# A change to a kernel

A Trainium2 kernel in raw Bass. Each change is traced through the code before it is run; then its result is given, and at the end why.

## The inputs

From the reference program:

~~~python
D_MODEL = 1024
BATCH = 1
SEQ = 1024
DEPTH = 1
N_MEM = 256
D_MIX = D_MODEL
D_A = D_MIX // 4
D_B = D_MIX // 4
D_C = D_MIX // 2
H_A = 4
H_B = 4
H_C = 4
DH_A = D_A // H_A
DH_B = D_B // H_B
DH_C = D_C // H_C
CHUNK = 128
CONV_B = 31
CONV_C = 4
CONV_F = 3
N_XHEADS = 4
DH_X = D_MODEL // N_XHEADS
D_FF = ((8 * D_MODEL // 3 + 255) // 256) * 256
D_IN = 2 * D_A + 2 * D_B + 2 * D_C + 2 * H_C
RMS_EPS = 1e-6
LN_EPS = 1e-5
CHUNK_2 = 64
D_MIX_2 = D_MODEL
SWA_HEAD_DIM = 64
SWA_HEADS = (D_MIX_2 // 2) // SWA_HEAD_DIM
SWA_KV_HEADS = 2
SWA_WIDTH = SWA_HEADS * SWA_HEAD_DIM
SWA_KV_WIDTH = SWA_KV_HEADS * SWA_HEAD_DIM
WINDOW = 128
WINDOW_CHUNKS = WINDOW // CHUNK_2
HGRN_HEAD_DIM = 128
HGRN_WIDTH = D_MIX_2 - SWA_WIDTH
HGRN_HEADS = HGRN_WIDTH // HGRN_HEAD_DIM
IN_SIZES = (SWA_WIDTH, SWA_KV_WIDTH, SWA_KV_WIDTH,
            HGRN_WIDTH, HGRN_WIDTH, HGRN_WIDTH, HGRN_WIDTH)
D_IN_2 = sum(IN_SIZES)
IN_SPLITS = [int(v) for v in np.cumsum(IN_SIZES)[:-1]]
def setup_inputs(seed=0):
    out = dict(first_inputs(seed))
    for name, value in second_inputs(seed + 1).items():
        if name != "x":
            out[name + "_2"] = value
    return out
def setup_inputs(seed=0):
    import zlib
    import numpy as np
    out = dict(_drawn_inputs(seed))
    spreads = {}
    factors = {'b_igate': 42.587,
     'ln_a_g': 8.0,
     'ln_a_b': 8.0,
     'conv_b_b': 2.668,
     'gn_b_g': 5.74,
     'gn_b_b': 4.96,
     'conv_c_b': 2.8,
     'hn_c_g': 5.831,
     'skip_c': 8.0,
     'norm_x_g': 8.0,
     'norm_mem_g': 8.0,
     'norm_ffn_g': 3.353,
     'conv_f_b': 4.245,
     'sinks_2': 64.0,
     'hgrn_lb_2': 6.256}
    for name, (base, spread) in spreads.items():
        noise = np.random.default_rng([zlib.crc32(name.encode()), seed]).standard_normal(out[name].shape)
        drawn = base * np.exp(spread * noise) if base else spread * noise
        out[name] = __import__('jax').numpy.asarray(drawn.astype(out[name].dtype))
    for name, factor in factors.items():
        out[name] = (out[name] * factor).astype(out[name].dtype)
    return out
~~~

## The kernel

This version passes the check below. Parts that the changes do not touch are left out, as marked.

~~~python
from contextlib import ExitStack
import numpy as np
import concourse.bass as bass
from concourse import mybir
F32 = mybir.dt.float32
F32R = mybir.dt.float32r
U32 = mybir.dt.uint32
ACT = mybir.ActivationFunctionType
ALU = mybir.AluOpType
AX = mybir.AxisListType.X
P = 128
T = 1024
D = 1024
KT = D // P
HALF = 512
CH = 128
NCH = T // CH
# ... lines 18 to 20 left out
NH = 4
# ... lines 22 to 29 left out
BLOCK0, PROD0 = {}, {}
# ... lines 31 to 62 left out
        self.eng, self.sem, self.n, self.turn = eng, sem, 0, 0
    def link(self, ins):
        ins.then_inc(self.sem, 1)
        self.n += 1
        self.eng.wait_ge(self.sem, self.turn + self.n)
    def enter(self, i, first, per):
        self.turn, self.start, self.per = (i - first) * per, self.n, per
    def leave(self, trips):
        assert self.n - self.start == self.per, self.n - self.start
        self.n, self.turn = self.start + trips * self.per, 0
def program(nc, ap):
    ctx = ExitStack()
    with ctx:
        semaphores = {}
        def s(name):
            if name not in semaphores:
                semaphores[name] = ctx.enter_context(nc.semaphore(name))
            return semaphores[name]
# ... lines 81 to 101 left out
        act_hi = place("act_hi", [P, KT, T], F32R)
        act_lo = place("act_lo", [P, KT, T], F32R)
# ... lines 104 to 106 left out
        W = place("work", [P, FT, T])
        TMP = place("tmp", [P, 4, T])
        rstd = place("rstd", [P, T])
        cst = place("cst", [P, NKEPT])
        phase = place("phase", [P, 512])
        cols = place("cols", [P, NCOLS])
        small = place("small", [P, 64])
        epsc = place("epsc", [P, 4])
# ... lines 115 to 120 left out
        hi_as_f32 = act_hi[:, :, :].bitcast(F32)
        lo_free = place("lo_free", [P, 4, T], over="act_lo", offset=4 * T)
        hi_free = place("hi_free", [P, 4, T], over="act_hi", offset=4 * T)
        G = ctx.enter_context(nc.psum_tensor("products", [P, 2, T], F32))
        N = ctx.enter_context(nc.psum_tensor("others", [P, 2, T], F32))
# ... lines 126 to 131 left out
        def col(name, k):
            return cols[:, COL[name] + k:COL[name] + k + 1]
        Wc = W[:, :, :].rearrange("p k (c t) -> p k c t", t=CH)
# ... lines 135 to 137 left out
        Tc = TMP[:, :, :].rearrange("p k (c t) -> p k c t", t=CH)
        flat = W[:, :, :].rearrange("p k t -> p (k t)")
        tflat = TMP[:, :, :].rearrange("p k t -> p (k t)")
        sq = [TMP[:, 0, :], TMP[:, 1, :]]
        ssum, root = TMP[:, 2, :], TMP[:, 3, :]
        ident, ones, blk = const("ident"), const("ones"), const("blk")
# ... lines 144 to 147 left out
        heads = lambda v: v.rearrange("p (h t) -> p h t", h=NH)
        xcs, xvs, qT, qw, kT, kw, Wt, Pm = (heads(ml(n)) for n in range(8))
        winter, emm, Et, dn = (heads(ml(8 + n)) for n in range(4))
        vt = ml(12, 2).rearrange("p (h t) -> p h t", h=NH)
        Cst = ml(14, 2).rearrange("p (h t) -> p h t", h=NH)
        sel = phase[:, :].rearrange("p (h t) -> p h t", h=NH)
# ... lines 154 to 157 left out
        Gf = G[:, :, :].rearrange("p a t -> p (a t)")
        Nf = N[:, :, :].rearrange("p a t -> p (a t)")
        Gb = [heads(Gf[:, 512 * n:512 * n + 512]) for n in range(4)]
        Nb = [heads(Nf[:, 512 * n:512 * n + 512]) for n in range(4)]
        z2_tile = [20, 21, 16, 17, 18, 19, 4, 5, 6, 7, 0, 1, 2, 3, 8, 9, 10, 11, 12, 13, 14, 15]
        z2_slots = [G[:, 0, :], G[:, 1, :], N[:, 1, :]] + [G[:, (n + 1) % 2, :] for n in range(3, 22)]
        sw_prob = [TMP[:, 0, :], TMP[:, 1, :]]
        sw_pT = TMP[:, 2, :]
# ... lines 166 to 183 stand in the diff
        std_slots = [N[:, 0, :], N[:, 1, :], G[:, 0, :], G[:, 1, :]]
        mix_jobs = [(ones, 256, [W[:, 10, :], W[:, 11, :]]), (blk, 64, [W[:, 2, :]]), (blk, 64, [W[:, 3, :]])]
        hn_jobs = [(ones, P, [W[:, 4 + n, :]]) for n in range(4)]
        gm_tokens = hi_free[:, 2:4, :].rearrange("p a t -> p (a t)")
        block = ctx.enter_context(nc.Block())
        @block.sync
        def _(sp):
# ... lines 191 to 210 left out
        def _(pool):
# ... lines 212 to 214 left out
            def split(b, turn, slot, low_only=False):
                if low_only:
                    pool.wait_ge(s("kv_high"), low_only(b) + 1)
                else:
                    pool.wait_ge(s(f"weights_loaded{slot}"), 16 * (turn + 1))
# ... lines 220 to 224 left out
                pool.tensor_tensor(w_lo[:, slot, :], w_raw[:, slot, :], w_hi[:, slot, :].bitcast(F32),
                                   ALU.subtract).then_inc(s("weights_split"), 1)
# ... lines 227 to 249 left out
            for k in range(KT):
                pool.wait_ge(s("px_y"), k + 1)
                pool.tensor_tensor(W[:, k, :], W[:, k, :], W[:, 8 + k, :], ALU.add).then_inc(s("px_h"), 1)
            split_blocks(BLOCK0["ffn2"] + 2, NBLOCKS)
            for k in range(1, KT, 2):
                pool.wait_ge(s("pf_y"), k + 1)
                pool.tensor_tensor(W[:, k, :], W[:, k, :], W[:, 8 + k, :], ALU.add).then_inc(s("pf_h_odd"), 1)
        @block.tensor
        def _(pe):
# ... lines 259 to 293 left out
            def gemm(name, n, ready, hi=act_hi, lo=act_lo, width=T, after_two=None, beside=None):
                b, p = BLOCK0[name], PROD0[name]
                peel = 2 + n % 2
                for j in range(peel):
                    project(b + j, p + j, (b + j) % 2, G[:, (p + j) % 2, :], hi, lo, width, ready if j == 0 else None,
                            beside if j == 0 else None)
                    if j == 1 and after_two:
                        after_two()
                with pe.Fori(peel, n, 2) as i:
                    for j in range(2):
                        project(i + (b + j), i + (p + j), (b + peel + j) % 2, G[:, (p + peel + j) % 2, :], hi, lo, width)
# ... lines 305 to 413 left out
            def memory_sums(x):
                def run():
                    pe.wait_ge(s(x + "_mem_sq"), 1)
                    for k in range(KT):
                        last = pe.matmul(N[:, 1, 0:MEM], ones, flat[:, 12 * T + k * MEM:12 * T + (k + 1) * MEM],
                                         start=(k == 0), stop=(k == KT - 1))
                    last.then_inc(s(x + "_mem_sums"), 1)
                return run
            def cross(x):
# ... lines 423 to 425 left out
                def scores(c, slot):
                    pe.wait_ge(s("xa_q_staged"), c + 1 + XA0[x])
                    for h in range(NH):
                        for k in range(2):
                            last = pe.matmul(score_slots[slot][:, MEM * h:MEM * (h + 1)], qs[slot][:, 2 * h + k, :],
                                             keys[:, 2 * h + k, :], start=(k == 0), stop=(k == 1))
                    last.then_inc(s("xa_scores"), 1)
# ... lines 433 to 488 left out
            def total(out, tile):
# ... lines 490 to 492 left out
                last.then_inc(s("fin_totals"), 1)
            def window_scores(u):
                i = u // 4
                pe.wait_ge(s("evacuated"), PROD0["z2"] + 3 + i)
# ... lines 497 to 510 left out
            def window_turn(u):
                pe.wait_ge(s("sw_probs"), u + 1)
                if u:
                    pe.wait_ge(s("sw_out"), u)
# ... lines 515 to 518 left out
                last.then_inc(s("sw_turned"), 1)
            def window_values(u):
# ... lines 521 to 530 left out
                last.then_inc(s("sw_pv"), 1)
            def turn_values():
                pe.wait_ge(s("evacuated"), PROD0["z2"] + 3)
                for c in range(NCH):
                    last = pe.transpose(sw_turn[:, c * CH:(c + 1) * CH], W[:, 21, c * CH:(c + 1) * CH], ident)
                last.then_inc(s("sw_v_turned"), 1)
            def z2():
                b, p = BLOCK0["z2"], PROD0["z2"]
                def beside(n):
                    def run(k):
                        if k == 1 and n == 3:
                            turn_values()
                        if k == 2 and n < 19:
                            window_scores(n - 3)
                        if k == 4 and 4 <= n < 20:
# ... lines 546 to 551 stand in the diff
                    project(b + n, p + n, (b + n) % 2, z2_slots[n], act_hi, act_lo, T, "z2" if n == 0 else None,
                            beside(n) if n >= 3 else None, free=free)
                    if n == 1:
                        pe.wait_ge(s("evacuated"), p)
                        pe.wait_ge(s("fin_sum"), KT)
                        total(N[:, 0, :], fin_sum)
                    if n == 2:
# ... lines 559 to 620 stand in the diff
                                          [(s("cb_done"), 2), (s("evacuated"), PROD0["out1"])]])
            gmlp()
            mlstm()
            pe.wait_ge(s("ml_kept"), NCH + 1)
            standardize("hn", hn_jobs, [[(s("ml_h"), NCH + 1)]] * 4)
            pe.wait_ge(s("std_root"), STD0["hn"][0] + 1)
            gemm("out1", 8, lambda k: (s("y1_lo"), max(4, k + 1)), after_two=memory_sums("1"))
            def attention(x):
                gemm("k" + x, 8, "m" + x, m_hi, m_lo, MEM)
                value_gemm("v" + x)
                gemm("q" + x, 8, "q" + x, after_two=norm_sums("q" + x))
                cross(x)
                pe.wait_ge(s("xa_o_lo"), NCH + 1 + XA0[x])
                gemm("xo" + x, 8, None)
            attention("1")
            ffn("ffn1")
            z2()
# ... lines 638 to 651 stand in the diff
            ffn("ffn2")
            norm_sums("pf")()
        @block.scalar
        def _(act):
            chain = Chain(act, s("act_chain"))
            def apart():
                act.wait_ge(s("consts"), 32)
            def squares(name, src, ready, before_last=None):
                for k in range(KT):
# ... lines 661 to 665 left out
                    act.activation(sq[k % 2], src(k), ACT.Square).then_inc(s("squares"), 1)
            def roots(name):
                act.wait_ge(*norm("token_sums", name, 1, 1))
                chain.link(act.activation(root, N[:, 0, :], ACT.Ln, bias=epsc[:, 0:1], scale=1.0 / D))
                act.activation(rstd[:, :], root, ACT.Exp, scale=-0.5).then_inc(s("roots"), 1)
            def weights_high(x, n):
# ... lines 672 to 674 left out
                act.activation(w_hi[:, b % 2, :], w_raw[:, b % 2, :], ACT.Copy).then_inc(s("kv_high"), 1)
            def split_high(name, src, gain, ready=None, beside=None):
                for k in range(KT):
# ... lines 678 to 681 left out
                    act.activation(act_hi[:, k, :], src(k), ACT.Identity, scale=col(gain, k)).then_inc(s("operand_hi"), 1)
            def standardize(name, jobs):
                job0, done = STD0[name]
                for t in range(sum(len(tiles) for _, _, tiles in jobs)):
                    act.wait_ge(s("std_centred"), done + t + 1)
                    tile = [tile for _, _, tiles in jobs for tile in tiles][t]
                    act.activation(hi_free[:, t, :], tile, ACT.Square).then_inc(s("std_sq"), 1)
# ... lines 689 to 691 left out
                for n in range(len(jobs)):
                    act.activation(lo_free[:, n, :], lo_free[:, n, :], ACT.Exp, scale=-0.5).then_inc(s("std_root"), 1)
# ... lines 694 to 707 left out
            for k in range(KT):
                act.wait_ge(s(f"x_in{k}"), 16)
                act.activation(act_hi[:, k, :], W[:, k, :], ACT.Identity, scale=col("mix1", k)).then_inc(s("operand_hi"), 1)
                if k >= 2:
                    act.wait_ge(*norm("squares_summed", "z1", k - 1))
                act.activation(sq[k % 2], W[:, k, :], ACT.Square).then_inc(s("squares"), 1)
# ... lines 714 to 719 left out
            act.activation(rowE[0:NH, :], rowE[0:NH, :], ACT.Ln, bias=1.0).then_inc(s("row_log"), 1)
            for n in range(2):
                act.wait_ge(s("evacuated"), E0 + 4 + n)
# ... lines 723 to 726 left out
            for n in range(4):
                act.wait_ge(s("evacuated"), E0 + 10 + n)
# ... lines 729 to 794 left out
            def cross(x):
# ... lines 796 to 808 left out
                def chunk(c, slot, ahead=3):
                    act.wait_ge(s("xa_turned"), c + 1 + XA0[x])
                    act.activation(pT, N[:, 1, :], ACT.Copy).then_inc(s("xa_pT"), 1)
# ... lines 812 to 819 left out
                act.wait_ge(s("evacuated"), PROD0["xo" + x])
# ... lines 821 to 829 left out
            def ffn(name, two_tile_function):
                def hidden(c):
# ... lines 832 to 840 left out
                    for j in range(2):
                        act.wait_ge(s("ff_hidden"), 2 * c + j + 1 + FF0[name])
                        act.activation(g_hi[:, j, :], W[:, 16 + j, :], ACT.Copy).then_inc(s("ff_g_hi"), 1)
# ... lines 844 to 864 left out
            for k in range(KT):
                act.wait_ge(s("evacuated"), PROD0["z2"] - KT + k + 1)
                act.activation(act_hi[:, k, :], W[:, k, :], ACT.Identity, scale=fold[:, k:k + 1]).then_inc(s("operand_hi"), 1)
                act.activation(fin_sq(k), W[:, k, :], ACT.Square).then_inc(s("fin_squares"), 1)
                load(ap["parked"][:, k, :], W[:, k, :], "parked")
            load(phase[:, :], ap["consts"][:, CST["hg_reset"]:CST["hg_reset"] + 512], "phase2_in")
            def window_exponentials(u):
                o = 20 * (u % 2)
                act.wait_ge(s("sw_negmax"), u + 1)
                for n in range(4):
                    act.activation(sw_prob[u % 2][:, n * 256:(n + 1) * 256], sw_prob[u % 2][:, n * 256:(n + 1) * 256], ACT.Exp,
                                   bias=small[:, o + 8 + n:o + 9 + n], accum_out=small[:, o + 12 + n:o + 13 + n])
                act.activation(small[:, o + 16:o + 20], small[:, o + 4:o + 8], ACT.Exp).then_inc(s("sw_exps"), 1)
            def turned_probs(u):
                act.wait_ge(s("sw_turned"), u + 1)
                if u:
                    act.wait_ge(s("sw_pv"), u)
                act.activation(sw_pT, sw_turn, ACT.Copy).then_inc(s("sw_pT"), 1)
            def window_out(u):
                act.wait_ge(s("sw_pv"), u + 1)
                at = slice((u % 4) * 256, (u % 4) * 256 + 256)
# ... lines 886 to 892 stand in the diff
            chain.link(act.activation(fin_root, N[:, 0, :], ACT.Ln, bias=epsc[:, 2:3], scale=1.0 / D))
            act.activation(z2_scale, fin_root, ACT.Exp, scale=-0.5).then_inc(s("fin_roots"), 1)
            act.wait_ge(s("lb_diff"), 1)
            act.activation(small[:, 48:52], small[:, 48:52], ACT.Exp).then_inc(s("lb_exp"), 1)
            act.wait_ge(s("fin_totals"), 2)
            act.wait_ge(s("fin_roots"), 1)
            chain.link(act.activation(fin_root, N[:, 0, :], ACT.Ln, bias=epsc[:, 0:1], scale=1.0 / D))
            act.activation(fin_root, fin_root, ACT.Exp, scale=-0.5).then_inc(s("fin_roots"), 1)
            act.wait_ge(s("fin_roots"), 2)
            load(parked_scale, fin_root, "scale_out")
# ... lines 903 to 970 stand in the diff
            def post(name, nxt, gain, src_done, before_last=None, beside=None):
                squares(name, y_tile, src_done, before_last)
                roots(name)
                for k in range(KT):
                    if beside:
                        beside(k)
                    act.wait_ge(s(name + "_h"), k + 1)
                    act.activation(act_hi[:, k, :], W[:, k, :], ACT.Identity, scale=col(gain, k)).then_inc(s("operand_hi"), 1)
                    if k >= 2:
                        act.wait_ge(*norm("squares_summed", nxt, k - 1))
                    act.activation(sq[k % 2], W[:, k, :], ACT.Square).then_inc(s("squares"), 1)
# ... lines 982 to 1001 left out
        def _(dve):
            chain = Chain(dve, s("dve_chain"))
# ... lines 1004 to 1009 left out
            def sums(name, k):
                dve.wait_ge(*norm("squares", name, k + 1))
                if k:
                    dve.wait_ge(*norm("squares_summed", name, k))
                    dve.tensor_tensor(ssum, ssum, sq[k % 2], ALU.add).then_inc(s("squares_summed"), 1)
# ... lines 1015 to 1018 left out
            def split_low(name, k, src, gain):
                dve.wait_ge(*operand_count("operand_hi", name, k + 1))
                dve.scalar_tensor_tensor(act_lo[:, k, :], src(k), col(gain, k), hi_as_f32[:, k, :], ALU.mult,
                                         ALU.subtract).then_inc(s("operand_lo"), 1)
            def low(name, k, tile, hi_count):
                dve.wait_ge(s(name + "_hi"), hi_count)
                dve.tensor_tensor(act_lo[:, k, :], tile, hi_as_f32[:, k, :], ALU.subtract).then_inc(s(name + "_lo"), 1)
# ... lines 1026 to 1045 left out
            dve.memset(epsc[:, 0:1], RMS_EPS).then_inc(s("eps"), 1)
            dve.memset(epsc[:, 1:2], LN_EPS).then_inc(s("eps"), 1)
# ... lines 1048 to 1272 left out
                        dve.tensor_tensor(TMP[:, j, :], ff_slots[j], rstd[:, :], ALU.mult).then_inc(s("evacuated"), 1)
# ... lines 1274 to 1300 left out
                        dve.tensor_tensor(target(o), target(o), ff_slots[o % 4], ALU.add).then_inc(s("evacuated"), 1)
# ... lines 1302 to 1314 left out
                    dve.tensor_tensor(target(o), target(o), ff_slots[o % 4], ALU.add).then_inc(s("evacuated"), 1)
# ... lines 1316 to 1357 left out
            def z2_low(k):
                dve.wait_ge(*operand_count("operand_hi", "z2", k + 1))
                dve.scalar_tensor_tensor(act_lo[:, k, :], W[:, k, :], fold[:, k:k + 1], hi_as_f32[:, k, :], ALU.mult,
                                         ALU.subtract).then_inc(s("operand_lo"), 1)
            dve.wait_ge(s("fold"), 4)
            for o in range(KT):
                dve.wait_ge(s("product_quarters"), 4 * (BLOCK0["z2"] - 2) + o + 1)
                dve.tensor_tensor(W[:, o, :], W[:, o, :], ff_slots[o % 4], ALU.add).then_inc(s("evacuated"), 1)
# ... lines 1366 to 1376 left out
            for k in range(1, KT):
                if k > 1:
                    dve.wait_ge(s("fin_sum1"), k - 1)
                dve.tensor_tensor(fin_sq(0), fin_sq(0), fin_sq(k), ALU.add).then_inc(s("fin_sum1"), 1)
# ... lines 1381 to 1387 left out
            def window_largest(u):
# ... lines 1389 to 1392 left out
                if u >= 2:
                    dve.wait_ge(s("sw_turned"), u - 1)
# ... lines 1395 to 1400 left out
                link(dve.scalar_tensor_tensor(split3(pr), split3(sw_score), 0.125,
                                              mask.rearrange("p (a m) -> p a m", a=1).to_broadcast(shape), ALU.mult, ALU.min))
                link(dve.tensor_reduce(of(0), pr.rearrange("p (j m) -> p j m", m=256), AX, ALU.max))
                link(dve.tensor_tensor(of(0), of(0), sinks, ALU.max))
                link(dve.tensor_tensor(of(4), sinks, of(0), ALU.subtract))
                dve.tensor_scalar(of(8), of(0), -1.0, None, ALU.mult).then_inc(s("sw_negmax"), 1)
            def window_probs(u):
                o = 20 * (u % 2)
                of = lambda n: small[:, o + n:o + n + 4]
                dve.wait_ge(s("sw_exps"), u + 1)
                link(dve.tensor_tensor(of(12), of(12), of(16), ALU.add))
                link(dve.reciprocal(of(12), of(12)))
                pr = sw_prob[u % 2].rearrange("p (j m) -> p j m", m=256)
                dve.tensor_tensor(pr, pr, of(12).rearrange("p (j m) -> p j m", m=1).to_broadcast([P, 4, 256]), ALU.mult)\
                   .then_inc(s("sw_probs"), 1)
            def z2_out(n):
# ... lines 1417 to 1428 stand in the diff
                z2_out(n)
            for n in range(3, 19):
# ... lines 1431 to 1463 stand in the diff
                q_, f_, o = Wc[:, 0:4, c, :], Wc[:, 4:8, c, :], c % 2
                dve.wait_ge(s("hg_exp"), 4 * c + 3)
                dve.scalar_tensor_tensor(hg_K2[o], f_, 1.0, hg_K2[o], ALU.subtract, ALU.mult, reverse0=True).then_inc(s("hg_k2"), 1)
                dve.scalar_tensor_tensor(hg_Q1[o], q_, qscale, hg_Q1[o], ALU.mult, ALU.mult).then_inc(s("hg_qk"), 1)
                dve.scalar_tensor_tensor(hg_K1[o], f_, 1.0, hg_K1[o], ALU.subtract, ALU.mult, reverse0=True).then_inc(s("hg_qk"), 1)
                dve.wait_ge(s("hg_exp"), 4 * c + 4)
                link(dve.tensor_copy(hg_decay(c), parts(hg_Q2[o])[:, :, 63:64]))
                dve.scalar_tensor_tensor(hg_Q2[o], q_, qscale, hg_Q2[o], ALU.mult, ALU.mult).then_inc(s("hg_qk"), 1)
            def masked(c):
                dve.wait_ge(s("hg_scores"), c + 1)
# ... lines 1474 to 1525 stand in the diff
            def post(name, nxt, post_gain, gain, loaded=None, beside=None):
                have_rstd(name)
                for k in range(KT):
                    if loaded:
                        dve.wait_ge(*loaded(k))
                    link(dve.scalar_tensor_tensor(root, W[:, 8 + k, :], col(post_gain, k), rstd[:, :], ALU.mult, ALU.mult))
                    dve.tensor_tensor(W[:, k, :], W[:, k, :], root, ALU.add).then_inc(s(name + "_h"), 1)
# ... lines 1533 to 1541 left out
            to_tiles("out2", "pm", y_tile, False, None, lambda: memory("2"), residual)
# ... lines 1543 to 1563 left out
            for k in range(KT):
                normalised("pf", k, "post_ffn")
                if k % 2 == 0:
                    dve.wait_ge(s("pf_y"), k + 1)
                    dve.tensor_tensor(W[:, k, :], W[:, k, :], W[:, 8 + k, :], ALU.add).then_inc(s("pf_h"), 1)
# ... lines 1569 to 1657 left out
~~~

## The check

Each version is built for the chip and then run in the instruction-level simulator with its race detector on. The run must end, and the outputs must be finite and agree with the reference within bounds. A version can fail by a data race, a semaphore race, a deadlock, NaN or inf, wrong values, a read of memory that it has not written, or a refusal by the build. The simulator fills memory that was never written with NaN and refuses most reads of bytes that still belong to an earlier tile. The race detector takes semaphore waits and drains, with what follows from them, as order. Queue order serves between TensorE's matmuls and transposes, except in the row-tile case below; on another engine it does not order a compute instruction's write after an earlier compute instruction's read, whatever the distance. It also counts as data races, when nothing orders them, two engines on one PSUM bank and 32-partition quadrant, reads included; two matmuls from different row tiles of one tiling mode into one bank and quadrant; and two Pool instructions in which different Q7 cores both read or both write the same 16 partitions, the cores being counted from each operand's start partition. A wait on an engine's compute instruction covers its earlier compute instructions. Most reads of SBUF or PSUM bytes last written under another tensor's name are refused, padding included.

## Change 1, to the kernel above

~~~diff
--- before.py
+++ after.py
@@ -166,18 +166,25 @@
         sw_score, sw_turn = N[:, 0, :], N[:, 1, :]
         def unit_chunks(u):
             return (1, 0) if u % 4 == 0 else (2 * (u % 4), 2 * (u % 4) + 1)
-        hh = hi_free.rearrange("p k t -> p (k t)")
+        z2_dst = lambda n: TMP[:, (3, 0, 1, 2)[n - 18], :] if n >= 18 else W[:, z2_tile[n], :]
+        hh = lo_free.rearrange("p k t -> p (k t)")
         late = W[:, 20:22, :].rearrange("p k t -> p (k t)")
         pair_of = lambda v, n: [heads(v[:, 512 * (n + o):512 * (n + o) + 512]) for o in range(2)]
-        hg_Q1, hg_K1, hg_K2, hg_Q2 = (pair_of(hh, 2 * n) for n in range(4))
+        hg_Q1, hg_K1, hg_K2, hg_Q2 = ([heads(late[:, 512 * n:512 * n + 512]), heads(hh[:, 512 * n:512 * n + 512])] for n in range(4))
         hg_vtok, hg_k2tok = pair_of(rstd[:, :], 0)
-        hg_D1, hg_S = pair_of(late, 0)
-        hg_AT = heads(late[:, 1024:1536])
-        hg_squared = lo_free.rearrange("p k (c t) -> p k c t", t=CH)
-        hg_out = [Gb[3], Nb[0]]
-        hg_b = lambda c: heads(tflat[:, 512 * c:512 * c + 512])
-        hg_b_of = lambda h: tflat.rearrange("p (c h t) -> p c h t", h=NH, t=CH)[:, :, h, :]
+        hg_D1, hg_S = pair_of(hh, 4)
+        hg_AT = heads(hh[:, 3072:3584])
+        hg_cums = W[:, 12:16, :].rearrange("p k t -> p (k t)")
+        hg_b = lambda c: heads(hg_cums[:, 512 * c:512 * c + 512])
+        hg_b_of = lambda h: hg_cums.rearrange("p (c h t) -> p c h t", h=NH, t=CH)[:, :, h, :]
+        hg_sums = hg_cums
+        hg_sum = lambda c: hg_sums[:, 512 * c:512 * c + 512]
+        hg_gate = lambda c, h: TMP[:, (3, 0, 1, 2)[h], c * CH:(c + 1) * CH]
+        hg_turn_v, hg_turn_k, hg_score, hg_out = Nb[0], Nb[1], Nb[2], [Nb[3], Gb[0]]
+        hg_new = [Gb[2], Gb[3]]
+        hg_norm = Gf[:, 512:1024]
         hg_decay = lambda c: small[:, 8 * (c % 3):8 * (c % 3) + 8].rearrange("p (h t) -> p h t", t=1)
+        hg_batches = [(0, 4), (4, 6), (6, 8)]
         parked_scale = nc.dram_tensor("parked_scale", (P, T), F32, kind="Internal").ap()
         fin_sq = lambda k: W[:, 8 + k, :]
         z2_scale, fin_sum, fin_root = rstd[:, :], TMP[:, 3, :], TMP[:, 3, :]
@@ -546,6 +553,9 @@
                             window_turn(n - 4)
                         if k == 6 and 4 <= n < 20:
                             window_values(n - 4)
+                        if k == 4 and n == 21:
+                            hgrn_turn(0)
+                            hgrn_scores(0)
                     return run
                 for n in range(22):
                     free = p - 3 + n if n < 3 else p + n - 2 if n < 5 else p + n - 1
@@ -559,62 +569,69 @@
                         pe.wait_ge(s("fin_roots"), 1)
                         pe.wait_ge(s("fin_sum1"), KT - 1)
                         total(N[:, 0, :], fin_sq(0))
+            def hgrn_turn(c):
+                pe.wait_ge(s("hg_k2"), c + 1)
+                if c:
+                    pe.wait_ge(s("hg_tokens"), 2 * c)
+                else:
+                    pe.wait_ge(s("sw_out"), 16)
+                for h in range(NH):
+                    pe.transpose(hg_turn_v[:, h, :], Wc[:, 8 + h, c, :], ident)
+                for h in range(NH):
+                    last = pe.transpose(hg_turn_k[:, h, :], hg_K2[c % 2][:, h, :], ident)
+                last.then_inc(s("hg_turned"), 1)
+            def hgrn_scores(c):
+                pe.wait_ge(s("hg_qk"), 3 * c + 2)
+                if c:
+                    pe.wait_ge(s("hg_masked"), c)
+                for h in range(NH):
+                    last = pe.matmul(hg_score[:, h, :], hg_K1[c % 2][:, h, :], hg_Q1[c % 2][:, h, :], start=True, stop=True)
+                last.then_inc(s("hg_scores"), 1)
             def mixer2():
-                pe.wait_ge(s("evacuated"), PROD0["out2"])
-                pe.wait_ge(s("hg_init"), 2)
-                def turn(c):
-                    pe.wait_ge(s("hg_k2"), c + 1)
-                    if c:
-                        pe.wait_ge(s("hg_tokens"), 2 * c)
-                    for h in range(NH):
-                        pe.transpose(Gb[1][:, h, :], Wc[:, 8 + h, c, :], ident)
-                    for h in range(NH):
-                        last = pe.transpose(Gb[2][:, h, :], hg_K2[c % 2][:, h, :], ident)
-                    last.then_inc(s("hg_turned"), 1)
-                def scores(c):
-                    pe.wait_ge(s("hg_qk"), 3 * c + 2)
-                    if c:
-                        pe.wait_ge(s("hg_masked"), c)
-                    for h in range(NH):
-                        last = pe.matmul(Gb[0][:, h, :], hg_K1[c % 2][:, h, :], hg_Q1[c % 2][:, h, :], start=True, stop=True)
-                    last.then_inc(s("hg_scores"), 1)
-                def intra(c):
-                    pe.wait_ge(s("hg_masked"), c + 1)
+                def updates(c):
                     pe.wait_ge(s("hg_tokens"), 2 * c + 2)
-                    if c >= 2:
-                        pe.wait_ge(s("hg_gated"), c - 1)
-                        pe.wait_ge(s("hg_squares"), c - 1)
-                    for h in range(NH):
-                        last = pe.matmul(hg_out[c % 2][:, h, :], hg_vtok[:, h, :], hg_AT[:, h, :], start=(h == 0), stop=False,
-                                         skip_group_check=True)
-                    last.then_inc(s("hg_intra"), 1)
-                def updates(c):
                     if c:
                         pe.wait_ge(s("hg_S"), 2 * c)
                     for h in range(NH):
                         for sub in range(2 if c + 1 < NCH else 1):
                             r = slice(64 * sub, 64 * sub + 64)
-                            last = pe.matmul(Nb[2 + sub][:, h, :], hg_k2tok[r, h, :], hg_vtok[r, h, :], start=True, stop=True)
+                            last = pe.matmul(hg_new[sub][:, h, :], hg_k2tok[r, h, :], hg_vtok[r, h, :], start=True, stop=True)
                     last.then_inc(s("hg_update"), 1)
                 def inter(c, sub):
                     pe.wait_ge(s("hg_qk"), 3 * c + 3)
-                    if c or sub:
-                        pe.wait_ge(s("hg_S"), 2 * c + sub)
+                    pe.wait_ge(s("hg_S"), 2 * c + sub)
                     r = slice(64 * sub, 64 * sub + 64)
                     for h in range(NH):
-                        last = pe.matmul(hg_out[c % 2][:, h, r], hg_S[:, h, :], hg_Q2[c % 2][:, h, r], start=False,
-                                         stop=(sub == 1 and h == 3), skip_group_check=True)
+                        last = pe.matmul(hg_out[c % 2][:, h, r], hg_S[:, h, :], hg_Q2[c % 2][:, h, r],
+                                         start=(sub == 0 and h == 0), stop=(sub == 1 and h == 3), skip_group_check=True)
                     last.then_inc(s("hg_inter"), 1)
-                turn(0)
-                scores(0)
+                def intra(c):
+                    pe.wait_ge(s("hg_masked"), c + 1)
+                    pe.wait_ge(s("hg_tokens"), 2 * c + 2)
+                    for h in range(NH):
+                        last = pe.matmul(hg_out[c % 2][:, h, :], hg_vtok[:, h, :], hg_AT[:, h, :], start=(c == 0 and h == 0),
+                                         stop=False, skip_group_check=True)
+                    last.then_inc(s("hg_intra"), 1)
+                def square_sums(c):
+                    pe.wait_ge(s("hg_squares"), c + 1)
+                    if c:
+                        pe.wait_ge(s("hg_summed"), c)
+                    pe.matmul(hg_norm, ones, hg_sum(c), start=True, stop=True).then_inc(s("hr_sums"), 1)
+                pe.wait_ge(s("evacuated"), PROD0["out2"])
                 for c in range(NCH):
+                    if c:
+                        if c >= 2:
+                            pe.wait_ge(s("hg_gated"), c - 1)
+                        inter(c, 0)
+                    updates(c)
                     intra(c)
-                    updates(c)
-                    inter(c, 0)
+                    inter(c, 1)
                     if c + 1 < NCH:
-                        turn(c + 1)
-                        scores(c + 1)
-                    inter(c, 1)
+                        hgrn_turn(c + 1)
+                        hgrn_scores(c + 1)
+                    if c:
+                        square_sums(c - 1)
+                square_sums(NCH - 1)
             pe.wait_ge(s("consts"), 32)
             gemm("z1", 17, "z1", beside=lambda k: square_sum("z1", k))
             standardize("mix", mix_jobs, [[(s("gelus"), 4)], [(s("cb_done"), 1)],
@@ -638,14 +655,8 @@
             mixer2()
             pe.wait_ge(s("sw_o_lo"), 4)
             pe.wait_ge(s("hg_gated"), NCH)
-            pe.wait_ge(s("hg_squares"), NCH)
-            for n in range(4):
-                for h in range(2):
-                    c = slice(h * HALF, (h + 1) * HALF)
-                    last = pe.matmul(std_slots[n][:, c], ones, lo_free[:, n, c], start=True, stop=True)
-                last.then_inc(s("hr_sums"), 1)
-            pe.wait_ge(s("hr_root"), 1)
-            gemm("out2", 8, lambda k: (s("y2_lo"), max(1, k - 3)), after_two=memory_sums("2"))
+            gemm("out2", 8, lambda k: (s("y2_lo"), NH * (len(hg_batches) - 1) + k - 3) if k > 3 else (s("sw_o_lo"), 4),
+                 after_two=memory_sums("2"))
             norm_sums("pm")()
             attention("2")
             norm_sums("px")()
@@ -886,7 +897,7 @@
                 act.activation(W[:, 16 + u // 4, at], sw_turn[:, 0:256], ACT.Copy).then_inc(s("sw_out"), 1)
             def z2_function(n):
                 if n >= 0 and z2_tile[n] // 4 in (0, 1, 3):
-                    tile = W[:, z2_tile[n], :]
+                    tile = z2_dst(n)
                     act.wait_ge(s("evacuated"), PROD0["z2"] + n + 1)
                     act.activation(tile, tile, ACT.Sigmoid if z2_tile[n] // 4 == 1 else ACT.Silu).then_inc(s("z2_act"), 1)
             act.wait_ge(s("fin_totals"), 1)
@@ -903,68 +914,93 @@
             act.wait_ge(s("sw_v_turned"), 1)
             act.activation(W[:, 21, :], sw_turn, ACT.Copy).then_inc(s("sw_v"), 1)
             window_exponentials(0)
+            def logs(h):
+                act.wait_ge(s("hg_f"), h + 1)
+                act.activation(hg_b_of(h), W[:, 4 + h, :].rearrange("p (c t) -> p c t", t=CH), ACT.Ln).then_inc(s("hg_log"), 1)
             for n in range(4, 20):
                 z2_function(n - 1 if n > 6 else -1)
+                if n == 12:
+                    act.wait_ge(s("fin_totals"), 2)
+                    for h in range(NH):
+                        logs(h)
                 turned_probs(n - 4)
                 if n < 19:
                     window_exponentials(n - 3)
                 window_out(n - 4)
             z2_function(19)
-            act.wait_ge(s("hg_f"), 4)
-            act.wait_ge(s("scale_out"), 16)
-            for h in range(NH):
-                act.activation(hg_b_of(h), W[:, 4 + h, :].rearrange("p (c t) -> p c t", t=CH), ACT.Ln).then_inc(s("hg_log"), 1)
-            z2_function(20)
-            z2_function(21)
-            act.wait_ge(s("evacuated"), PROD0["out2"])
             def exponentials(c):
                 act.wait_ge(s("hg_d"), 2 * c + 1)
                 if c >= 2:
                     act.wait_ge(s("hg_scores"), c - 1)
-                act.activation(hg_Q1[c % 2], hg_D1, ACT.Exp).then_inc(s("hg_exp"), 1)
-                act.activation(hg_K1[c % 2], hg_D1, ACT.Exp, scale=-1.0).then_inc(s("hg_exp"), 1)
+                act.activation(hg_K1[c % 2], hg_D1 if c else hg_Q1[0], ACT.Exp, scale=-1.0).then_inc(s("hg_exp"), 1)
+                act.activation(hg_Q1[c % 2], hg_D1 if c else hg_Q1[0], ACT.Exp).then_inc(s("hg_exp"), 1)
                 act.wait_ge(s("hg_d"), 2 * c + 2)
                 act.activation(hg_K2[c % 2], hg_K2[c % 2], ACT.Exp).then_inc(s("hg_exp"), 1)
                 if c >= 2:
-                    act.wait_ge(s("hg_inter"), 2 * c - 2)
+                    act.wait_ge(s("hg_inter"), 2 * c - 3)
                 act.activation(hg_Q2[c % 2], hg_b(c), ACT.Exp).then_inc(s("hg_exp"), 1)
             def tokens(c):
                 act.wait_ge(s("hg_turned"), c + 1)
                 if c:
                     act.wait_ge(s("hg_update"), c)
-                act.activation(hg_vtok, Gb[1], ACT.Copy).then_inc(s("hg_tokens"), 1)
-                act.activation(hg_k2tok, Gb[2], ACT.Copy).then_inc(s("hg_tokens"), 1)
+                    act.wait_ge(s("hg_intra"), c)
+                else:
+                    act.wait_ge(s("evacuated"), PROD0["out2"])
+                act.activation(hg_vtok, hg_turn_v, ACT.Copy).then_inc(s("hg_tokens"), 1)
+                act.activation(hg_k2tok, hg_turn_k, ACT.Copy).then_inc(s("hg_tokens"), 1)
             def squared(c):
-                act.wait_ge(s("hg_inter"), 2 * c + 2)
-                act.activation(hg_squared[:, :, c, :], hg_out[c % 2], ACT.Square).then_inc(s("hg_squares"), 1)
+                act.wait_ge(s("hg_inter"), 2 * c + 1)
+                act.activation(heads(hg_sum(c)), hg_out[c % 2], ACT.Square).then_inc(s("hg_squares"), 1)
+            def summed(c):
+                act.wait_ge(s("hr_sums"), c + 1)
+                act.activation(hg_sum(c), hg_norm, ACT.Copy).then_inc(s("hg_summed"), 1)
+            def head_roots(n):
+                a, b = hg_batches[n]
+                act.wait_ge(s("hg_summed"), b)
+                part = hg_sums[:, 512 * a:512 * b]
+                chain.link(act.activation(part, part, ACT.Ln, bias=epsc[:, 0:1], scale=1.0 / P))
+                act.activation(part, part, ACT.Exp, scale=-0.5).then_inc(s("hr_root"), 1)
+            def recurrent_high(n):
+                a, b = hg_batches[n]
+                t = slice(a * CH, b * CH)
+                act.wait_ge(s("hr_y"), b)
+                for h in range(NH):
+                    act.activation(act_hi[:, 4 + h, t], W[:, h, t], ACT.Copy).then_inc(s("y2_hi"), 1)
             def attention_high(n):
                 act.activation(act_hi[:, n, :], W[:, 16 + n, :], ACT.Copy).then_inc(s("sw_o_hi"), 1)
             exponentials(0)
+            z2_function(20)
+            z2_function(21)
+            act.wait_ge(s("evacuated"), PROD0["out2"])
+            tokens(0)
             exponentials(1)
-            tokens(0)
             for c in range(NCH):
                 if c:
                     squared(c - 1)
                 if c + 1 < NCH:
                     tokens(c + 1)
-                if c % 2 == 0:
-                    attention_high(c // 2)
                 if c + 2 < NCH:
                     exponentials(c + 2)
+                if c >= 2:
+                    summed(c - 2)
+                if 1 <= c <= 4:
+                    attention_high(c - 1)
+                if c == 5:
+                    head_roots(0)
+                if c == 7:
+                    head_roots(1)
+                    recurrent_high(0)
             squared(NCH - 1)
+            summed(NCH - 2)
+            summed(NCH - 1)
+            head_roots(2)
+            act.wait_ge(s("sw_o_hi"), 4)
+            act.wait_ge(s("hg_inter"), 2 * NCH - 1)
+            act.wait_ge(s("hg_S"), 2 * NCH - 1)
             load(W[:, 20:22, :], ap["memT2"], "2_mem_in")
-            for n in range(4):
-                act.wait_ge(s("hr_sums"), n + 1)
-                chain.link(act.activation(W[:, 16 + n, :], std_slots[n], ACT.Ln, bias=epsc[:, 0:1], scale=1.0 / P))
-            def hgrn_root(n):
-                act.activation(W[:, 16 + n, :], W[:, 16 + n, :], ACT.Exp, scale=-0.5).then_inc(s("hr_root"), 1)
-            hgrn_root(0)
-            for n in range(4):
-                if n < 3:
-                    hgrn_root(n + 1)
-                act.wait_ge(s("hr_y"), n + 1)
-                act.activation(act_hi[:, 4 + n, :], W[:, n, :], ACT.Copy).then_inc(s("y2_hi"), 1)
-            act.wait_ge(s("y2_lo"), 4)
+            recurrent_high(1)
+            recurrent_high(2)
+            act.wait_ge(s("y2_lo"), 4 * len(hg_batches))
             load(rstd[:, :], parked_scale, "scale_in")
             for k in range(KT):
                 load(W[:, k, :], ap["parked"][:, k, :], f"x_in{k}")
@@ -1417,12 +1453,17 @@
                 product("z2", n)
                 if z2_tile[n] == 0:
                     dve.wait_ge(s("parked"), 16 * KT)
-                dve.tensor_tensor(W[:, z2_tile[n], :], z2_slots[n], z2_scale, ALU.mult).then_inc(s("evacuated"), 1)
+                dve.tensor_tensor(z2_dst(n), z2_slots[n], z2_scale, ALU.mult).then_inc(s("evacuated"), 1)
             def forget(n):
                 h = z2_tile[n] - 4
                 dve.wait_ge(s("z2_act"), h + 1)
                 dve.tensor_scalar(W[:, 4 + h, :], W[:, 4 + h, :], small[:, 52 + h:53 + h], small[:, 48 + h:49 + h],
                                   ALU.mult, ALU.add).then_inc(s("hg_f"), 1)
+            def cumulated(c):
+                dve.wait_ge(s("hg_log"), NH)
+                dve.wait_ge(s("phase2_in"), 16)
+                part = hg_cums[:, 512 * c:512 * c + 512]
+                dve.tensor_tensor_scan(part, phase[:, :], part, 0.0, ALU.mult, ALU.add).then_inc(s("hg_b"), 1)
             dve.wait_ge(s("fin_roots"), 1)
             dve.wait_ge(s("parked"), 16 * KT)
             for n in range(3):
@@ -1431,33 +1472,28 @@
                 window_largest(n - 3)
                 if 4 <= z2_tile[n - 1] < 8:
                     forget(n - 1)
+                if n in (13, 14, 15, 16):
+                    cumulated(2 * (n - 13))
+                    cumulated(2 * (n - 13) + 1)
                 window_probs(n - 3)
+                if n == 18:
+                    dve.wait_ge(s("scale_out"), 16)
                 z2_out(n)
+            dve.wait_ge(s("sw_turned"), 15)
             z2_out(19)
-            z2_out(20)
-            dve.wait_ge(s("hg_log"), NH)
-            dve.wait_ge(s("phase2_in"), 16)
-            for c in range(NCH):
-                part = tflat[:, 512 * c:512 * c + 512]
-                dve.tensor_tensor_scan(part, phase[:, :], part, 0.0, ALU.mult, ALU.add).then_inc(s("hg_b"), 1)
-            z2_out(21)
+            dve.wait_ge(s("sw_pv"), 16)
             qscale = float(P) ** -0.5
-            dve.wait_ge(s("evacuated"), PROD0["out2"])
-            dve.wait_ge(s("sw_out"), 16)
-            dve.memset(hg_AT, 0.0).then_inc(s("hg_init"), 1)
-            dve.memset(hg_S, 0.0).then_inc(s("hg_init"), 1)
-            dve.wait_ge(s("hg_init"), 2)
-            dve.wait_ge(s("hg_b"), 8)
-            dve.wait_ge(s("phase2_in"), 16)
             hmask = const("hg_mask").bitcast(U32).rearrange("p (a t) -> p a t", a=1).to_broadcast([P, NH, P])
             parts = lambda v: v.rearrange("p h (a t) -> p (h a) t", t=64)
             def decays(c):
-                if c:
+                if c == 0:
+                    dve.wait_ge(s("hg_b"), 8)
+                if c >= 2:
                     dve.wait_ge(s("hg_exp"), 4 * c - 2)
-                if c >= 2:
                     dve.wait_ge(s("hg_turned"), c - 1)
                 b_ = parts(hg_b(c))
-                dve.tensor_tensor(parts(hg_D1), b_, b_[:, :, 31:32].to_broadcast([P, 8, 64]), ALU.subtract).then_inc(s("hg_d"), 1)
+                dve.tensor_tensor(parts(hg_D1 if c else hg_Q1[0]), b_, b_[:, :, 31:32].to_broadcast([P, 8, 64]), ALU.subtract)\
+                   .then_inc(s("hg_d"), 1)
                 dve.tensor_tensor(parts(hg_K2[c % 2]), b_[:, :, 63:64].to_broadcast([P, 8, 64]), b_, ALU.subtract)\
                    .then_inc(s("hg_d"), 1)
             def weighted(c):
@@ -1474,52 +1510,74 @@
                 if c:
                     dve.wait_ge(s("hg_intra"), c)
                 dve.memset(small[:, 60:61], 0.0)
-                dve.copy_predicated(hg_AT, hmask, Gb[0]).then_inc(s("hg_masked"), 1)
+                dve.copy_predicated(hg_AT, hmask, hg_score).then_inc(s("hg_masked"), 1)
             def state(c, sub):
                 dve.wait_ge(s("hg_update"), c + 1)
-                dve.wait_ge(s("hg_inter"), 2 * c + sub + 1)
                 if c or sub:
+                    dve.wait_ge(s("hg_inter"), 2 * c + sub)
                     dve.wait_ge(s("hg_S"), 2 * c + sub)
+                if c == 0 and sub == 0:
+                    dve.tensor_copy(hg_S, hg_new[0]).then_inc(s("hg_S"), 1)
+                    return
                 for h in range(NH):
                     last = dve.scalar_tensor_tensor(hg_S[:, h, :], hg_S[:, h, :], hg_decay(c)[:, 2 * h + sub, :],
-                                                    Nb[2 + sub][:, h, :], ALU.mult, ALU.add)
+                                                    hg_new[sub][:, h, :], ALU.mult, ALU.add)
                 last.then_inc(s("hg_S"), 1)
             def gated(c):
                 dve.wait_ge(s("hg_squares"), c + 1)
-                dve.wait_ge(s("z2_act"), 12)
-                dve.scalar_tensor_tensor(Wc[:, 0:4, c, :], hg_out[c % 2], col("onorm", 0), Wc[:, 12:16, c, :], ALU.mult, ALU.mult)\
-                   .then_inc(s("hg_gated"), 1)
+                if c == 0:
+                    dve.wait_ge(s("z2_act"), 12)
+                for a, b in ((0, 1), (1, 4)):
+                    last = dve.scalar_tensor_tensor(Wc[:, a:b, c, :], hg_out[c % 2][:, a:b, :], col("onorm", 0),
+                                                    Tc[:, (a + 3) % 4:(a + 3) % 4 + b - a, c, :], ALU.mult, ALU.mult)
+                last.then_inc(s("hg_gated"), 1)
+            def normed(n):
+                a, b = hg_batches[n]
+                dve.wait_ge(s("hr_root"), n + 1)
+                dve.wait_ge(s("hg_gated"), b)
+                for c in range(a, b):
+                    dve.tensor_tensor(Wc[:, 0:4, c, :], Wc[:, 0:4, c, :], heads(hg_sum(c)), ALU.mult).then_inc(s("hr_y"), 1)
+            def recurrent_low(n):
+                a, b = hg_batches[n]
+                t = slice(a * CH, b * CH)
+                for h in range(NH):
+                    dve.wait_ge(s("y2_hi"), NH * n + h + 1)
+                    dve.tensor_tensor(act_lo[:, 4 + h, t], W[:, h, t], hi_as_f32[:, 4 + h, t], ALU.subtract).then_inc(s("y2_lo"), 1)
             def attention_low(n):
                 dve.wait_ge(s("sw_o_hi"), n + 1)
                 dve.tensor_tensor(act_lo[:, n, :], W[:, 16 + n, :], hi_as_f32[:, n, :], ALU.subtract).then_inc(s("sw_o_lo"), 1)
             decays(0)
+            z2_out(20)
+            weighted(0)
+            z2_out(21)
+            dve.memset(hg_AT, 0.0).then_inc(s("hg_init"), 1)
+            dve.wait_ge(s("hg_init"), 1)
+            masked(0)
             decays(1)
-            weighted(0)
-            weighted(1)
-            masked(0)
             for c in range(NCH):
                 state(c, 0)
+                if c == 0:
+                    weighted(1)
+                if c + 2 < NCH:
+                    decays(c + 2)
+                if c + 1 < NCH:
+                    state(c, 1)
+                if c:
+                    gated(c - 1)
                 if c + 1 < NCH:
                     masked(c + 1)
                 if c + 2 < NCH:
-                    decays(c + 2)
-                if c:
-                    gated(c - 1)
-                if c + 1 < NCH:
-                    state(c, 1)
-                if c % 2:
-                    attention_low(c // 2)
-                if c + 2 < NCH:
                     weighted(c + 2)
+                if 2 <= c <= 5:
+                    attention_low(c - 2)
+                if c == 6:
+                    normed(0)
             gated(NCH - 1)
-            dve.wait_ge(s("hg_gated"), NCH)
-            for n in range(4):
-                dve.wait_ge(s("hr_root"), n + 1)
-                dve.tensor_tensor(W[:, n, :], W[:, n, :], W[:, 16 + n, :], ALU.mult).then_inc(s("hr_y"), 1)
-                if n:
-                    low("y2", 3 + n, W[:, n - 1, :], n)
-            dve.wait_ge(s("hr_y"), 4)
-            low("y2", 7, W[:, 3, :], 4)
+            normed(1)
+            recurrent_low(0)
+            normed(2)
+            recurrent_low(1)
+            recurrent_low(2)
             def normalised(name, k, gain):
                 dve.scalar_tensor_tensor(W[:, 8 + k, :], W[:, 8 + k, :], col(gain, k), rstd[:, :], ALU.mult, ALU.mult)\
                    .then_inc(s(name + "_y"), 1)
~~~

### Trace

1. Hunks in order.
- Definitions: `z2_dst` sends z2 products 18..21 to TMP tiles 3,0,1,2. `hh` moves to `lo_free`. Buffer 0 of Q1/K1/K2/Q2 goes into `late` (W 20,21), and buffer 1 into `hh[0:2048]`. D1, S and AT go to `hh[2048:3584]`. The logs and sums go to W 12..15. The banks become Nb0/Nb1 turns, Nb2 scores, Nb3/Gb0 outputs, Gb2/Gb3 updates, Gb1 norms.
- PE: `hgrn_turn(0)` and `hgrn_scores(0)` run inside product 21. `mixer2` puts inter(c,0) before intra and adds `square_sums`. The out2 readiness waits change.
- ACT: `logs` at n=12, a new `exponentials`, and `summed`, `head_roots`, `recurrent_high`.
- DVE: `cumulated` at n=13..16, TMP waits, a new order around z2_out(20) and z2_out(21), state(0,0) as a copy, and `normed` and `recurrent_low` in batches.

2. Space: the changed names are views of existing tensors. D1 is `hh[2048:2560]`, S `hh[2560:3072]`, AT `hh[3072:3584]`. All lie inside the 4096 elements of `lo_free`, and no two overlap.

3. Does a z2 destination overwrite live TMP data? Tile 18 goes to TMP 3 (`fin_root`), after `dve.wait_ge(s("scale_out"), 16)`. Tile 19 goes to TMP 0, last read as `sw_prob[0]` for u=14, after `sw_turned` 15. Tiles 20 and 21 go to TMP 1 and 2, after `sw_pv` 16. Those places are ordered.

4. Is `late` still holding window keys or values when decays(0) writes Q1[0] into W 20? The write follows `dve.wait_ge(s("sw_pv"), 16)`, which covers PE's last window matmuls and its earlier scores. K2[0] in W 21 has the same cover. `hh` is act_lo 4..7, still a z2 operand. Its first writers (the AT memset, D1 in decays(1)) follow z2_out(21), behind product 21.

5. Can turn(0) inside product 21 stop progress? It needs `hg_k2` 1 from weighted(0), which follows decays(0) and z2_out(20). Product 20 is already issued by PE, and `exponentials(0)` needs only `hg_d` 1 and 2. Turn(0) also waits `sw_out` 16, so Nb0..Nb3 are drained of window readers. None of these depends on product 21, so there is no cycle.

6. The first exponentials trip, c=0. DVE writes the difference with `parts(hg_D1 if c else hg_Q1[0])` and raises `hg_d` to 1. ACT waits for it, then issues:
`act.activation(hg_K1[c % 2], hg_D1 if c else hg_Q1[0], ACT.Exp, scale=-1.0)`
`act.activation(hg_Q1[c % 2], hg_D1 if c else hg_Q1[0], ACT.Exp)`
The first reads `late[0:512]` and writes `late[512:1024]`. The second reads and writes `late[0:512]`.

7. What orders the second instruction's write after the first one's read? The first increments `hg_exp` to 1, but ACT does not wait on `hg_exp` between the two. There is no `chain.link` or drain. The `hg_d` and `hg_scores` waits stand before the first instruction, and the next `hg_d` wait comes after the second. Only ACT queue order remains, and the check says that on an engine other than TensorE this does not order a write after an earlier read. The order K1 before Q1 gives the right values in sequence, but not an edge for the detector.

8. Could another engine's wait supply the edge? DVE waits `hg_exp` 3 in weighted(0), after both instructions, and nothing returns to ACT between them. For c=1 the source is D1 and the destinations are K1[1] and Q1[1], so the pair does not overlap. For c=2 and 7 it is again D1, guarded by `hg_exp` 4c-2 on DVE. Only c=0 has the conflict, and it occurs on every run. The neighbouring DVE code does close this kind of pair: `link(dve.tensor_copy(hg_decay(c), parts(hg_Q2[o])...))` stands before the in-place write of Q2.

9. State counts. inter(0,0) is omitted, so inter(c,0) completes count 2c and inter(c,1) completes 2c+1. For c=0, state(0,0) is a copy that sets `hg_S` 1, and inter(0,1) needs 1. For c=3, inter(3,0) needs `hg_S` 6, and state(3,0) needs `hg_inter` 6. For c=7, inter(7,1) needs 15 and gives 15. ACT `squared(7)` asks for 15. The counts agree.

10. Accumulation bits. For c=0, intra starts the bank at h=0 and inter(0,1) adds. For c=3, inter(3,0) with h=0 starts and clears bank Gb0. The other heads overwrite their first 64 columns, then intra adds there and overwrites columns 64..127. By the Trainium skill's PSUM page, clear bits overwrite and set bits accumulate, so the sums are right. Re-use of the bank waits `hg_gated` c-1.

11. Norm sums. square_sums(3) in PE trip 4 needs `hg_squares` 4 and `hg_summed` 3. ACT trip 4 gives squared(3) and then summed(2), whose `hr_sums` 3 came in PE trip 3. ACT's intervening tokens(5) and exponentials(6) need PE's turn(5), already issued, and DVE's decays(6). The last `summed(7)` needs `hr_sums` 8. No deadlock appears.

12. Late writes over `hh`: recurrent_low(0) overwrites Q1[1], K2[1], D1 and AT ranges. It follows gated(7), which waits `hg_squares` 8 and therefore `hg_inter` 15, beyond every PE reader and DVE's state(7,0). `y2_lo` reaches 12, and gemm asks 8+k-3, so k=7 gets 12. hg_sum(c) overwrites hg_b(c) only after `hg_inter` 2c+1, which follows weighted(c) and its waited exponentials.

13. The certain fault is the unordered ACT read and write of `hg_Q1[0]` in exponentials(0). It is met before mixer2's main loop, whatever the schedule. The values may well be correct, while the race detector should report a write-after-read pair on SBUF. The forecast is a data race.

Verdict before the run: it fails with a data race (chance of passing: 9 in 100).

### Result

The version passed the check. It also gave the right result on a Trainium2 chip.

## Why change 1 passed

A near version failed with a data race:

~~~text
RaceCondition: Single-core race (core 0)
WRITE(act_hi_49) without proper synchronization with prior op READ(hi_free_69) which is PE instruction #7871, but this WRITE is only synchronized with PE instructions through #7862.
Prior Instruction I-4599 :  PE Matmult wait:S[hg_tokens]>=16 out=[dt.float32@products_set:[[2048, 128], [1, 128]]] in=[dt.float32@hi_free_69_set+3072:[[4096, 128], [1, 128]], dt.float32@rstd_56_set:[[1024, 128], [1, 128]]] start_tensor_calc=False stop_tensor_calc=False tile_size=(128, 128) tile_position=(0, 0) 
[cut]
~~~

From that version to this one:

~~~diff
--- before.py
+++ after.py
@@ -168,5 +168,5 @@
             return (1, 0) if u % 4 == 0 else (2 * (u % 4), 2 * (u % 4) + 1)
         z2_dst = lambda n: TMP[:, (3, 0, 1, 2)[n - 18], :] if n >= 18 else W[:, z2_tile[n], :]
-        hh = hi_free.rearrange("p k t -> p (k t)")
+        hh = lo_free.rearrange("p k t -> p (k t)")
         late = W[:, 20:22, :].rearrange("p k t -> p (k t)")
         pair_of = lambda v, n: [heads(v[:, 512 * (n + o):512 * (n + o) + 512]) for o in range(2)]
@@ -656,5 +656,5 @@
             pe.wait_ge(s("sw_o_lo"), 4)
             pe.wait_ge(s("hg_gated"), NCH)
-            gemm("out2", 8, lambda k: (s("y2_lo"), max(0, k - 3) * len(hg_batches)) if k > 3 else (s("sw_o_lo"), 4),
+            gemm("out2", 8, lambda k: (s("y2_lo"), NH * (len(hg_batches) - 1) + k - 3) if k > 3 else (s("sw_o_lo"), 4),
                  after_two=memory_sums("2"))
             norm_sums("pm")()
~~~

The riskiest place is the memory behind `hh`. With `hh = lo_free...`, AT, at `hh[:, 3072:3584]`, lies in act_lo tile 7, columns 0 to 511. `recurrent_high(0)` therefore writes act_hi, where no recurrence operand lives. The later writer of the shared bytes, `recurrent_low(0)`, follows `gated(7)`. That waits for `hg_squares` 8, and `squared(7)` waits for `hg_inter` 15, which PE raises after `intra(7)`.

The near version used `hi_free`. Its message names a read at offset 3072 beside `rstd`, under `hg_tokens` >= 16: AT and `hg_vtok` in `intra(7)`. The unprinted writer is likely `recurrent_high(0)`. It is called in ACT trip 7 after only `hr_y` 4, and nothing orders it after that matmul.

The other changed line matters too. Low parts are counted batch by batch, so tile 4 is complete at `y2_lo` 4 * 2 + 1 = 9. The new expression asks for 9, 10, 11 and 12; the near one asked for 3, 6, 9 and 12. The message does not show that fault (not run separately).

The in-place Exp on `hg_Q1[0]` was accepted. The second ACTIVATE itself reads those bytes before writing them, which likely replaces the first as the read compared; no message shows this. On the chip, the skill's strict FIFO for ScalarE and the same element order make it harmless, and the chip result was right.

The trace in hindsight. Steps 7 and 8 went wrong, and step 13 rested on them; step 6 reads the code correctly. Step 7 took "on an engine other than TensorE this does not order a write after an earlier read" as certain for an instruction that updates `hg_Q1[0]` in place. The rule as stated does point that way, and the run contradicts that reading for this pair. Step 8 offered the `link` before the Q2 update as proof, though that link may serve the `hg_decay` copy. The printed code showed that `act.activation(hg_Q1[c % 2], hg_D1 if c else hg_Q1[0], ACT.Exp)` reads the very bytes it writes, behind the first read on a FIFO engine. That called for doubt instead of a certain fault on every run.

Step 12 closed the low writes correctly, but checked `y2_lo` only at k=7, where the near formula also gives 12. k=4 is the telling case. It also never asked about `recurrent_high(0)`, whose act_hi target is safe only because `hh` is in act_lo.

To carry over. When finished parts are written back in batches while a recurrence still runs, check which scratch shares bytes with each early write, and count the readiness semaphore for the first tile, not only the last. An in-place update behind another read of the same bytes on one FIFO engine, in the same element order, is weak ground for forecasting a certain race.
